# A change to a kernel

A Trainium2 kernel in Tile. Each change is traced through the code before it is run; then its result is given, and at the end why.

## The inputs

From the reference program:

~~~python
D_MODEL = 1024
BATCH = 1
SEQ = 256
DEPTH = 2
GRID_W = 64
CTX_LEN = 256
EPS = 1e-6
POOL_WINDOWS = (2, 4, 8, 16)
POOL_GROUPS = 4
POOL_GROUP_DIM = D_MODEL // 16
POOL_WIDTH = POOL_GROUPS * POOL_GROUP_DIM
SGU_CHUNK = 128
SGU_HEADS = 4
SGU_HEAD_DIM = D_MODEL // 16
SGU_WIDTH = SGU_HEADS * SGU_HEAD_DIM
NA_HEAD_DIM = 64
NA_HEADS = D_MODEL // 128
NA_WIDTH = NA_HEADS * NA_HEAD_DIM
NA_KH = 8
NA_KW = 16
ROPE_THETA = 10000.0
N_BRANCH = 3
D_FF = 4 * D_MODEL
P_END = POOL_WIDTH
U_END = P_END + SGU_WIDTH
VS_END = U_END + SGU_WIDTH
Q_END = VS_END + NA_WIDTH
K_END = Q_END + NA_WIDTH
V_END = K_END + NA_WIDTH
PROJ_COLS = V_END + N_BRANCH * D_MODEL
SPLIT_POINTS = (P_END, U_END, VS_END, Q_END, K_END, V_END)
N_MIXERS = 3
D_FF_2 = 4 * D_MODEL
NORM_EPS = 1e-6
ROPE_BASE = 10000.0
A_HEADS = 8
A_DQK = D_MODEL // (2 * A_HEADS)
A_DV = D_MODEL // A_HEADS
A_CHUNK = 128
A_IN = 2 * A_HEADS * A_DQK + A_HEADS * A_DV + D_MODEL + 4 * A_HEADS
SWA_HEADS = 16
def setup_inputs(seed=0):
    out = dict(first_inputs(seed))
    for name, value in second_inputs(seed + 1).items():
        if name != "x":
            out[name + "_2"] = value
    return out
def setup_inputs(seed=0):
    import zlib
    import numpy as np
    out = dict(_drawn_inputs(seed))
    spreads = {}
    factors = {'na_rpb': 7.042,
     'norm_mix_2': 6.592,
     'norm_ffn_2': 4.599,
     'mlstm_head_norm_2': 8.0,
     'swa_sink_2': 8.0,
     'final_norm_2': 2.797}
    for name, (base, spread) in spreads.items():
        noise = np.random.default_rng([zlib.crc32(name.encode()), seed]).standard_normal(out[name].shape)
        drawn = base * np.exp(spread * noise) if base else spread * noise
        out[name] = jnp.asarray(drawn.astype(out[name].dtype))
    for name, factor in factors.items():
        out[name] = (out[name] * factor).astype(out[name].dtype)
    return out
~~~

## The kernel

This version passes the check below. Parts that the changes do not touch are left out, as marked.

~~~python
import numpy as np
import ml_dtypes
import concourse.bacc as bacc
import concourse.bass as bass
import concourse.tile as tile
from concourse import mybir
from concourse.bass_utils import run_bass_kernel_spmd
F32 = mybir.dt.float32
F32R = mybir.dt.float32r
BF16 = mybir.dt.bfloat16
AF = mybir.ActivationFunctionType
ALU = mybir.AluOpType
AX = mybir.AxisListType
P = 128
D = 1024
KT = 8
T = 512
L = 256
EPS = 1e-6
NEG = -1e30
PAD = 8
LP = L + 2 * PAD
CTX, LAT = 0, 1
class Builder:
    def __init__(self, tc, io, stack):
        self.tc, self.nc, self.io = tc, tc.nc, io
        self.n = 0
        self.pending, self.owed, self.rate = [], 0.0, 0.0
        def pool(name, **kw):
            return stack.enter_context(tc.tile_pool(name=name, **kw))
        self.cp = pool("consts", bufs=1)
        self.xp = pool("xp", bufs=1)
        self.wp = pool("wp", bufs=1)
        self.pp = pool("pp", bufs=1, space=bass.MemoryType.PSUM)
# ... lines 35 to 51 stand in the diff
    def stt(self, out, a, scalar, b, op0, op1):
        return self.nc.vector.scalar_tensor_tensor(out, a, scalar, b, op0, op1)
    def mm(self, out, lhsT, rhs, start=True, stop=True, **kw):
        return self.nc.tensor.matmul(out, lhsT=lhsT, rhs=rhs, start=start, stop=stop, **kw)
    def tr(self, out, in_):
        k = in_.shape[0]
        return self.nc.tensor.transpose(out, in_, self.ident[:k, :k])
    def split(self, src, hi, lo):
        self.act(hi, src)
        self.nc.vector.tensor_sub(lo, src, hi.bitcast(F32))
    def wload(self, ap, kt):
        n = kt * P
        raw = self.wp.tile([P, n], F32, tag="raw", bufs=2, name=self.name("raw"))
        self.nc.sync.dma_start(raw, ap)
        hi = self.wp.tile([P, n], F32R, tag="whi", bufs=3, name=self.name("whi"))
# ... lines 67 to 69 left out
    def mm3(self, out, w, ks, xs, c0, c1):
        hi, lo = w
        last = len(ks) - 1
        for i, k in enumerate(ks):
            xh, xl = xs[i]
# ... lines 75 to 78 left out
    def group(self, tiles, ks_of, xs, cols, evac, mid=None):
        for a, e in cols:
            pss = [self.ps("mm")[:, :e - a] for _ in tiles]
            n = len(xs)
            for i in range(n):
                for ps, (d, w) in zip(pss, tiles):
                    k = ks_of(d)[i]
                    wh, wl = (x[:, k * P:(k + 1) * P] for x in w)
                    xh, xl = (x[:, a:e] for x in xs[i])
# ... lines 88 to 92 left out
            if mid:
                mid()
                mid = None
    def gemm(self, aps, xs, c0, evac, head=0, tail=0, order=(LAT, CTX), mid=None):
        kt, n = len(xs), len(aps)
        by_stream = [(L, T)] if c0 else [(s * L, (s + 1) * L) for s in order]
        i = 0
        while i < n:
            m = head if i == 0 else tail if i == n - tail else 1
            m = max(m, 1)
            tiles = [(i + j, self.wload(aps[i + j], kt)) for j in range(m)]
            last = i + m == n
            self.group(tiles, lambda d: range(kt), xs, by_stream if m > 1 else [(c0, T)], evac,
                       mid if last else None)
            self.drip()
            i += m
    def gemm2(self, aps, xs, c0, evac, tail=0, mid=None):
        n = len(aps)
        for i in range(n - tail):
            w = self.wload(aps[i], 8)
            for j in range(2):
                self.group([(2 * i + j, w)], lambda d: range(4 * (d % 2), 4 * (d % 2) + 4),
                           xs, [(c0, T)], evac)
            self.drip()
        if tail:
            ws = [self.wload(aps[i], 8) for i in range(n - tail, n)]
            for a, e in [(L, T)] if c0 else [(L, T), (0, L)]:
                for i, w in enumerate(ws):
                    for j in range(2):
                        d = 2 * (n - tail + i) + j
                        self.group([(d, w)], lambda d: range(4 * (d % 2), 4 * (d % 2) + 4),
                                   xs, [(a, e)], evac)
                if mid:
                    mid()
                    mid = None
    def load(self, pool, name, shape=None, dt=F32, tag=None):
        src = self.io[name]
# ... lines 130 to 132 left out
    def consts(self):
        nc, cp = self.nc, self.cp
        self.ident = self.load(cp, "ident")
# ... lines 136 to 147 left out
        for b in range(2):
# ... lines 149 to 152 left out
            ct = cp.tile([P, KT, 32], F32, name=f"ct{b}")
            nc.vector.memset(ct, 0.0)
            nc.vector.tensor_scalar_mul(ct[:, :, 0:2], th, 0.5)
            self.cT.append(ct)
        self.mod = [cp.tile([P, 6, KT, 2], F32, name=f"mod{i}") for i in range(4)]
    def mod_units(self, i, groups):
# ... lines 159 to 174 stand in the diff
                self.tr(pt[:, b, :], rows[:, b * P:(b + 1) * P])
            src = pt.rearrange("p b (g c) -> p g b c", g=4)[:, :, :, 0:2]
            bias = self.vec[i][:, 16 + cg * 8:16 + cg * 8 + 8]
            bias = bias.rearrange("p (g b) -> p g b", g=4).unsqueeze(3).to_broadcast([P, 4, 2, 2])
            dst = self.mod[i][:, cg].rearrange("p (g b) c -> p g b c", g=4)
            self.nc.vector.tensor_add(dst, src, bias)
        out = []
        for cg in groups:
            st = []
            out += [((i, cg), (lambda cg=cg, k=k, st=st: unit(cg, k, st))) for k in range(KT)]
        return out
    def drip(self, n=None):
        self.owed += self.rate if n is None else n
        while self.owed >= 1 and self.pending:
            self.owed -= 1
            self.pending.pop(0)[1]()
        self.owed = min(self.owed, 1.0)
    def need(self, i, cg):
        while any(key == (i, cg) for key, _ in self.pending):
            self.pending.pop(0)[1]()
    def scales(self, i, which):
        self.need(i, 3 * which)
        self.need(i, 1 + 3 * which)
        sc = self.mod[i][:, 1 + 3 * which]
        a = self.cp.tile([P, KT, 2], F32, name=f"A{i}_{which}")
        g = self.vec[i][:, 8 * which:8 * which + 8].unsqueeze(2).to_broadcast([P, KT, 2])
        self.stt(a, sc, 1.0, g, ALU.add, ALU.mult)
        return a, self.mod[i][:, 3 * which]
    def rstd_rows(self, src):
# ... lines 204 to 210 stand in the diff
            else:
                nc.vector.tensor_add(acc, acc, sq)
        ps = self.ps("T", (P, 2))
        for j in range(2):
            self.mm(ps[:, j:j + 1], acc[:, j * P:(j + 1) * P], self.mean)
# ... lines 216 to 227 stand in the diff
        c0, c1 = s * L, (s + 1) * L
# ... lines 229 to 241 stand in the diff
                a, b = max(c0, s * L), min(c1, (s + 1) * L)
                if a < b:
# ... lines 244 to 250 stand in the diff
        hid = {}
        def up(q, head=0):
# ... lines 253 to 264 stand in the diff
            self.gemm([w1[4 * q + j] for j in range(4)], xs, c0, evac, head=head)
            hid[q] = hs
        def down(q, **kw):
            self.gemm2([w2[q, d] for d in range(4)], hid.pop(q), c0, self.add_to_h(g2), **kw)
        up(0, head=3)
        for q in range(1, 8):
            up(q)
            down(q - 1)
# ... lines 273 to 284 stand in the diff
        pt = self.ps("T", (P, 4, P))
        for j in range(n):
            self.tr(pt[:, j, :], src[:, c0 + j * P:c0 + (j + 1) * P])
        for j in range(n):
            self.act(dst(c0 // P + j), pt[:, j, :])
    def attend_lat(self, q, k, v, vcol, hb, bias, sink=None):
        nc = self.nc
        outs = []
        for qt in range(2):
            S = self.ps("S")
            self.mm(S, q[hb:hb + 64, L + qt * P:L + (qt + 1) * P], k[hb:hb + 64, :])
# ... lines 296 to 302 stand in the diff
                nc.vector.tensor_scalar_mul(mx[:, 2:3], mx[:, 1:2], -1.0)
            else:
# ... lines 305 to 321 stand in the diff
    def attend_ctx(self, q, k, hb):
        nc = self.nc
        S = self.ps("S", (P, 2, L))
        for qt in range(2):
            self.mm(S[:, qt, :], q[hb:hb + 64, qt * P:(qt + 1) * P], k[hb:hb + 64, :L])
# ... lines 327 to 351 stand in the diff
                for hh in range(2):
                    self.mm(o[64 * hh:64 * hh + 64, qt, :], v[b][:, vcols[hh]:vcols[hh] + 64],
                            pts[hh][qt][:, b, :], start=(b == 0), stop=(b == nb - 1))
        o = o.rearrange("p a b -> p (a b)")
        self.split(o, a[0][:, c0:c0 + L], a[1][:, c0:c0 + L])
def block1(b, ph, l, xs, after):
    nc, io = b.nc, b.io
    c0 = 0 if l == 0 else L
    segs = 2 if l == 0 else 1
    streams = (LAT, CTX)
    swT = b.load(ph, f"swT{l}", tag="swT")
    sgb = b.load(ph, f"sgb{l}", tag="sgb")
    wpl = b.load(ph, f"wpl{l}", tag="wpl")
    if l == 0:
        b.rope1 = b.load(ph, "rope1")
        b.perm1 = b.load(ph, "perm1")
# ... lines 368 to 402 stand in the diff
        for tt in range(2):
            for j in range(2):
                col = t2 * L + tt * P
                b.tr(pt[:, tt, j * P:(j + 1) * P], vs[j][:, col:col + P])
        for tt in range(2):
            st, mv, r = b.sm(6), b.sm(2), b.sm(2)
            nc.vector.bn_stats(st, pt[:, tt, :])
# ... lines 410 to 443 stand in the diff
        add(y[:, :, 2:270], x[:, :, 1:269], x[:, :, 3:271])
# ... lines 445 to 451 stand in the diff
            nc.gpsimd.tensor_mul(t[r0:r1, s0:], sr[r0:r1, :, PAD:PAD + L], ic)
        nc.gpsimd.tensor_sub(t[:, s0:], t[:, s0:], p[:, :, PAD:PAD + L])
        ps = b.ps("mm")[:, c0:]
        b.mm(ps, wpl[:, j, :], t.rearrange("p s t -> p (s t)")[:, c0:])
        hi, lo = br[j][0][:, c0:], br[j][1][:, c0:]
        b.act(hi, ps, scale=pscale[:, j:j + 1])
# ... lines 458 to 469 stand in the diff
        b.pair_out(pts, vt, (2 * j * 64, (2 * j + 1) * 64), a, L)
        if l == 0:
# ... lines 472 to 534 stand in the diff
            return
        b.act(kT[j - 1][:, a:e], ps, scale=0.125)
# ... lines 537 to 565 stand in the diff
        c = slice(j * P, (j + 1) * P)
        nc.vector.tensor_tensor_scan(M[:, c], b.ones[:64], e[:, c], m0[:, j:j + 1],
# ... lines 568 to 584 stand in the diff
    b.mm(pb, b.ones[:64], dg.rearrange("p a b -> p (a b)"))
    bc = ph.tile([P, 2, 4, 64], F32, name="bc")
    b.act(bc.rearrange("p a b c -> p (a b c)"), pb)
    dcol = ph.tile([P, 4, 2, 4], F32, name="dcol")
    for hh in range(2):
        r = slice(64 * hh, 64 * hh + 64)
        nc.vector.tensor_copy(
# ... lines 592 to 598 stand in the diff
        for c in range(4):
# ... lines 600 to 625 stand in the diff
            b.gemm([win[6 + j] for j in range(2)], xs, 0, evac_k)
        b.gemm([win[2 * hf + j] for j in range(2)], xs, 0,
               lambda j, ps, a, e: b.act(qT[j][:, a:e], ps))
        for c in range(4):
            nc.gpsimd.memset(v1[c][:, :, P:P + 1], 1.0)
# ... lines 631 to 641 stand in the diff
                        kw[:, 2 * p:2 * p + 2, :],
                        kt[p][:, c * P:(c + 1) * P].rearrange("p (h d) -> p h d", d=64),
                        cols[:, 1, c, r0:r0 + 2].unsqueeze(2).to_broadcast([P, 2, 64]))
                for p in range(2):
                    pc = b.ps("mm", (P, 129), s="kv")
                    for hh in range(2):
                        b.mm(pc[64 * hh:64 * hh + 64, :], kw[:, 2 * p + hh, :],
                             v1[c][:, 2 * p + hh, :])
                    if j == 0:
                        b.act(Cs[0][:, dr, p, :], pc)
                    else:
                        b.stt(Cs[j][:, dr, p, :], Cs[j - 1][:, dr, p, :],
# ... lines 654 to 660 stand in the diff
            S = b.ps("S", (P, 4, P))
            for c in range(4):
                cc = slice(c * P, (c + 1) * P)
                b.mm(S[:, c, :], kT[j][r, cc], qT[j][r, cc])
            for dr in range(2):
# ... lines 666 to 684 stand in the diff
                nc.vector.tensor_mul(W, W, S)
                for c2 in range(2):
                    pn = b.ps("mm", (P, 2, 129), s="num")
                    for cc in range(2):
                        c = 2 * c2 + cc
                        b.mm(pn[:, cc, :], W[:, c, :], v1[c][:, h4, :],
# ... lines 691 to 700 left out
                    for cc in range(2):
                        dst = hs[2 * c2 + cc][:, h4, :]
                        if dr == 0:
                            b.act(dst, pn[:, cc, :P], scale=dn[:, 4 + cc:5 + cc])
                        else:
                            b.stt(dst, pn[:, cc, :P], dn[:, 4 + cc:5 + cc], dst,
                                  ALU.mult, ALU.add)
# ... lines 708 to 721 stand in the diff
    prj = project(0)
    hs = [heads(0, prj[0], prj[1], prj[3], states(0, prj[2], prj[3]))]
# ... lines 724 to 746 stand in the diff
    rope2 = b.load(ph, "rope2")
    perm2 = b.load(ph, "perm2")
# ... lines 749 to 770 stand in the diff
    b.gemm([win[10 + j] for j in range(2)], xs, 0, evac_v)
# ... lines 772 to 778 stand in the diff
                                    lambda qt: band[:, qt, :], sink[:, 2 * t + hh:2 * t + hh + 1]))
            vc.append((2 * (t // 4) + hh) * 64)
# ... lines 781 to 790 stand in the diff
        b = Builder(tc, io, stack)
        nc = tc.nc
# ... lines 793 to 811 stand in the diff
            b.rate = 0.0
            xs2 = []
# ... lines 814 to 820 stand in the diff
        A, S = xs2.pop()
        R = b.rstd_rows(lambda k: b.h[:, k, L:])
        for k in range(KT):
            hv = b.h[:, k, L:]
            b.stt(hv, hv, b.fin[:, k:k + 1], R, ALU.mult, ALU.mult)
        b.norm(xs2, LAT, A, S)
# ... lines 827 to 840 stand in the diff
    k, n = w.shape
    return w.reshape(k // P, P, n // P, P).transpose(2, 1, 0, 3).reshape(n // P, P, k)
def _pairs(w):
    t = _tiles(w.reshape(-1, 512, D)[0]) if w.shape[0] == 512 else None
    if t is None:
        return np.stack([_pairs(x) for x in w.reshape(-1, 512, D)])
# ... lines 847 to 851 left out
def _rope_tables(first):
    t = np.arange(L)
    r, c = (t // 64).astype(np.float32), (t % 64).astype(np.float32)
    inv = (np.float32(10000.0) ** (-np.arange(16, dtype=np.float32) / 16)).astype(np.float32)
    ang = np.concatenate([r[:, None] * inv, c[:, None] * inv], -1).astype(np.float32)
    cos, sin = np.cos(ang).T, np.sin(ang).T
# ... lines 858 to 864 stand in the diff
        if first:
            src, sg = (j + 1, -1.0) if j % 2 == 0 else (j - 1, 1.0)
        else:
            src, sg = (j + 32, -1.0) if j < 32 else (j - 32, 1.0)
        perm[h + src, i] = sg
    return tab, perm
def _rpb(rpb):
    t = np.arange(L)
    r, c = t // 64, t % 64
    st = np.clip(c - 8, 0, 48)
    ok = (c[None, :] >= st[:, None]) & (c[None, :] < st[:, None] + 16)
    dr = r[None, :] - r[:, None] + 7
    dc = np.clip(c[None, :] - c[:, None] + 15, 0, 30)
    return np.where(ok, rpb[:, dr, dc], np.float32(NEG)).reshape(8, 2, P, L)
def _layout(a):
# ... lines 880 to 893 left out
    for l in range(2):
# ... lines 895 to 907 left out
        wp = np.zeros((P, 2, P), np.float32)
# ... lines 909 to 925 left out
    w = a["mlstm_w_in_2"][0]
    wg = np.zeros((D, P), np.float32)
    for n, o in enumerate((0, 64, 32, 96)):
        wg[:, o:o + 8] = w[:, 3072 + 8 * n:3080 + 8 * n]
# ... lines 930 to 937 stand in the diff
    w = a["swa_w_in_2"][0]
    f["swin"] = _tiles(np.concatenate([w[:, qc], w[:, 1024:]], 1))
    f["swout"] = _tiles(a["swa_w_out_2"][0][qc])
    f["sink"] = np.tile(a["swa_sink_2"][0][order][None, :], (P, 1))
# ... lines 942 to 945 left out
def kernel(**inputs):
    arrays = _layout({n: np.asarray(v) for n, v in inputs.items()})
    nc = bacc.Bacc("TRN2", target_bir_lowering=False, num_devices=1)
    io = {n: nc.dram_tensor(n + "_in", v.shape, mybir.dt.from_np(v.dtype),
                            kind="ExternalInput").ap() for n, v in arrays.items()}
    io["out"] = nc.dram_tensor("out_T", (P, KT, L), F32, kind="ExternalOutput").ap()
# ... lines 952 to 956 left out
~~~

## The check

Each version is built for the chip and then run in the instruction-level simulator with its race detector on. The run must end, and the outputs must be finite and agree with the reference within bounds. A version can fail by a data race, a semaphore race, a deadlock, NaN or inf, wrong values, a read of memory that it has not written, or a refusal by the build. The simulator fills memory that was never written with NaN and refuses most reads of bytes that still belong to an earlier tile. Tile gives a tile its slot at its first write; tiles of one tag take their slots in the order in which the code first writes them, while other ready work may be reordered; a deadlock over slots is found when the kernel is built. The race detector takes semaphore waits and drains, with what follows from them, as order. Queue order serves between TensorE's matmuls and transposes, except in the row-tile case below; on another engine it does not order a compute instruction's write after an earlier compute instruction's read, whatever the distance. It also counts as data races, when nothing orders them, two engines on one PSUM bank and 32-partition quadrant, reads included; two matmuls from different row tiles of one tiling mode into one bank and quadrant; and two Pool instructions in which different Q7 cores both read or both write the same 16 partitions, the cores being counted from each operand's start partition. A wait on an engine's compute instruction covers its earlier compute instructions. Most reads of SBUF or PSUM bytes last written under another tensor's name are refused, padding included.

## Change 1, to the kernel above

~~~diff
--- before.py
+++ after.py
@@ -35,17 +35,15 @@
     def name(self, s):
         self.n += 1
         return f"{s}_{self.n}"
-    def X(self, shape=(P, T), dt=F32, s="x"):
-        return self.xp.tile(list(shape), dt, tag="X", bufs=48, name=self.name(s),
-                            padded_shape=None)
-    def T2(self, shape=(P, T), dt=F32, s="t2"):
-        return self.xp.tile(list(shape), dt, tag="T2", bufs=10, name=self.name(s))
-    def T1(self, shape=(P, L), dt=F32, s="t1"):
-        return self.xp.tile(list(shape), dt, tag="T1", bufs=10, name=self.name(s))
+    SLOTS = {"A": 16, "B": 16, "Y": 8, "G": 2, "Q": 15, "E": 2, "W": 4, "T1": 10}
+    def t(self, tag, shape=(P, T), dt=F32):
+        return self.xp.tile(list(shape), dt, tag=tag, bufs=self.SLOTS[tag], name=self.name(tag))
+    def T1(self, shape=(P, L)):
+        return self.t("T1", shape)
     def sm(self, n, s="sm"):
         return self.xp.tile([P, n], F32, tag="sm", bufs=24, name=self.name(s))
     def ps(self, tag, shape=(P, T), s=None):
-        bufs = {"mm": 3, "S": 2, "T": 2, "md": 1}[tag]
+        bufs = {"mm": 3, "S": 2, "T": 2, "acc": 1}[tag]
         return self.pp.tile(list(shape), F32, tag=tag, bufs=bufs, name=self.name(s or tag))
     def act(self, out, in_, func=AF.Copy, **kw):
         return self.nc.scalar.activation(out, in_, func, **kw)
@@ -159,16 +157,16 @@
         w, ct = self.io[f"wmod{i}"], self.cT[i // 2]
         def unit(cg, k, st):
             if k == 0:
-                st.append(self.ps("md", (P, L)))
+                st.append(self.ps("acc", (P, L)))
             ps = st[0]
-            raw = self.wp.tile([P, 1024], F32, tag="mraw", bufs=2, name=self.name("mraw"))
+            raw = self.wp.tile([P, 1024], F32, tag="mraw", bufs=1, name=self.name("mraw"))
             self.nc.sync.dma_start(raw, w[k * P:(k + 1) * P, cg * 1024:(cg + 1) * 1024])
             for g in range(4):
                 self.mm(ps[32 * g:32 * g + 32, :], ct[:, k, :], raw[:, g * L:(g + 1) * L],
                         start=(k == 0), stop=(k == KT - 1))
             if k < KT - 1:
                 return
-            rows = self.T1(s="mrow")
+            rows = self.T1()
             self.act(rows, ps)
             pt = self.ps("T", (P, 2, P))
             for b in range(2):
@@ -204,7 +202,7 @@
         nc = self.nc
         acc = None
         for k in range(KT):
-            sq = self.T1(s="sq")
+            sq = self.T1()
             self.act(sq, src(k), AF.Square)
             if acc is None:
                 acc = sq
@@ -216,12 +214,12 @@
         v, r = self.sm(2), self.sm(2)
         nc.vector.tensor_scalar(v, ps, EPS, None, ALU.add)
         nc.gpsimd.tensor_tensor(r, v, self.m05[:, :2], ALU.pow)
-        dg = self.T1((P, 2, P), s="dg")
+        dg = self.T1((P, 2, P))
         for j in range(2):
             nc.vector.tensor_scalar_mul(dg[:, j], self.ident, r[:, j:j + 1])
         pr = self.ps("T", (P, L))
         self.mm(pr, self.ones, dg.rearrange("p a b -> p (a b)"))
-        R = self.T1(s="R")
+        R = self.T1()
         self.act(R, pr)
         return R
     def norm(self, xs, s, A, S):
@@ -229,13 +227,13 @@
         R = self.rstd_rows(lambda k: self.h[:, k, c0:c1])
         for k in range(KT):
             xh, xl = xs[k]
-            t = self.T1(s="nt")
+            t = self.T1()
             self.stt(t, self.h[:, k, c0:c1], A[:, k, s:s + 1], R, ALU.mult, ALU.mult)
             self.act(xh[:, c0:c1], t, AF.Identity, bias=S[:, k, s:s + 1])
             self.stt(xl[:, c0:c1], t, S[:, k, s:s + 1], xh[:, c0:c1].bitcast(F32),
                      ALU.add, ALU.subtract)
-    def new_xs(self, n=KT):
-        return [(self.X(dt=F32R, s="xh"), self.X(dt=F32R, s="xl")) for _ in range(n)]
+    def new_xs(self, tag, n=KT):
+        return [(self.t(tag, dt=F32R), self.t(tag, dt=F32R)) for _ in range(n)]
     def add_to_h(self, g):
         def evac(d, ps, c0, c1):
             for s in range(2):
@@ -244,7 +242,7 @@
                     hv = self.h[:, d, a:b]
                     self.stt(hv, ps[:, a - c0:b - c0], g[:, d, s:s + 1], hv, ALU.mult, ALU.add)
         return evac
-    def mlp(self, i, xs, c0, mid=None, before_last=None):
+    def mlp(self, i, xs, c0, tag, mid=None, before_last=None):
         w1, w2 = self.io[f"ff1_{i}"], self.io[f"ff2_{i}"]
         self.need(i, 5)
         g2 = self.mod[i][:, 5]
@@ -253,12 +251,12 @@
             hs = []
             def evac(j, ps, a, b):
                 n = b - a
-                r = self.T2(s="r")[:, :n]
+                r = self.t("Q")[:, :n]
                 self.act(r, ps, AF.Relu)
-                sq = self.T2(s="r2")[:, :n]
+                sq = self.t("Q")[:, :n]
                 self.nc.vector.tensor_mul(sq, r, r)
                 if j == len(hs):
-                    hs.append((self.X(dt=F32R, s="hh"), self.X(dt=F32R, s="hl")))
+                    hs.extend(self.new_xs(tag, 1))
                 hi, lo = hs[j]
                 self.act(hi[:, a:b], r, AF.Square)
                 self.nc.vector.tensor_sub(lo[:, a:b], sq, hi[:, a:b].bitcast(F32))
@@ -273,12 +271,12 @@
         if before_last:
             before_last()
         down(7, tail=3, mid=mid)
-    def rope(self, dst, src, perm, tab, q):
+    def rope(self, dst, src, perm, tab):
         ps = self.ps("T", (P, L))
         self.mm(ps, perm, src)
-        t1, t2 = self.T1(s="ro"), self.T1(s="ro")
-        self.nc.gpsimd.tensor_mul(t1, src, tab[:, 2 * q, :])
-        self.nc.vector.tensor_mul(t2, ps, tab[:, 2 * q + 1, :])
+        t1, t2 = self.T1(), self.T1()
+        self.nc.gpsimd.tensor_mul(t1, src, tab[:, 0, :])
+        self.nc.vector.tensor_mul(t2, ps, tab[:, 1, :])
         self.nc.vector.tensor_add(dst, t1, t2)
     def to_tokens(self, src, dst, c0):
         n = (T - c0) // P
@@ -296,7 +294,7 @@
             mx = self.sm(4)
             nc.vector.reduce_max(mx[:, 0:1], S[:, :L], axis=AX.X)
             ne = L + (1 if sink is not None else 0)
-            Sb = self.T1((P, L + 1), s="Sb")
+            Sb = self.T1((P, L + 1))
             nc.vector.tensor_tensor_reduce(Sb[:, :L], S[:, L:], bias(qt), 1.0, mx[:, 0:1],
                                            ALU.add, ALU.max, mx[:, 1:2])
             if sink is None:
@@ -305,17 +303,17 @@
                 nc.gpsimd.tensor_scalar_add(Sb[:, L:L + 1], sink, 0.0)
                 nc.vector.tensor_scalar(mx[:, 2:3], mx[:, 1:2], sink, -1.0, ALU.max, ALU.mult)
             den = self.sm(3)
-            e = self.T2((P, T + 1), s="pr")
+            e = self.t("E", (P, T + 1))
             self.act(e[:, :L], S[:, :L], AF.Exp, bias=mx[:, 2:3], accum_out=den[:, 0:1])
             self.act(e[:, L:L + ne], Sb[:, :ne], AF.Exp, bias=mx[:, 2:3], accum_out=den[:, 1:2])
             nc.vector.tensor_add(den[:, 2:3], den[:, 0:1], den[:, 1:2])
             nc.vector.reciprocal(den[:, 0:1], den[:, 2:3])
-            pn = self.T2(s="pn")
-            nc.vector.tensor_scalar_mul(pn, e[:, :T], den[:, 0:1])
+            pn = e[:, :T]
+            nc.vector.tensor_scalar_mul(pn, pn, den[:, 0:1])
             pt = self.ps("T", (P, 4, P))
             for b in range(4):
                 self.tr(pt[:, b, :], pn[:, b * P:(b + 1) * P])
-            pT = self.T2((P, 4, P), s="pT")
+            pT = self.t("W", (P, 4, P))
             self.act(pT, pt)
             outs.append(pT)
         return outs
@@ -327,25 +325,24 @@
         mx, den = self.sm(4), self.sm(4)
         nc.vector.reduce_max(mx[:, 0:2], S, axis=AX.X)
         nc.vector.tensor_scalar_mul(mx[:, 2:4], mx[:, 0:2], -1.0)
-        e = self.T2((P, T + 1), s="pr")
+        e = self.t("E", (P, T + 1))
         for qt in range(2):
             self.act(e[:, qt * L:(qt + 1) * L], S[:, qt, :], AF.Exp, bias=mx[:, 2 + qt:3 + qt],
                      accum_out=den[:, qt:qt + 1])
         nc.vector.reciprocal(den[:, 2:4], den[:, 0:2])
-        pn = self.T2((P, 2, L), s="pn")
+        pn = e[:, :T].rearrange("p (a b) -> p a b", a=2)
         for qt in range(2):
-            nc.vector.tensor_scalar_mul(pn[:, qt, :], e[:, qt * L:(qt + 1) * L],
-                                        den[:, 2 + qt:3 + qt])
+            nc.vector.tensor_scalar_mul(pn[:, qt, :], pn[:, qt, :], den[:, 2 + qt:3 + qt])
         outs = []
         pt = self.ps("T", (P, 2, 2, P))
         for qt in range(2):
             for b in range(2):
                 self.tr(pt[:, qt, b, :], pn[:, qt, b * P:(b + 1) * P])
-        pT = self.T2((P, 4, P), s="pT")
+        pT = self.t("W", (P, 4, P))
         self.act(pT, pt.rearrange("p a b c -> p (a b) c"))
         return [pT[:, 0:2, :], pT[:, 2:4, :]]
     def pair_out(self, pts, v, vcols, a, c0):
-        o = self.ps("mm", (P, 2, P), s="pv")
+        o = self.ps("acc", (P, 2, P), s="pv")
         nb = pts[0][0].shape[1]
         for qt in range(2):
             for b in range(nb):
@@ -368,35 +365,42 @@
         b.icnt = b.load(ph, "icnt")
     pscale = b.vec[l][:, 64:66]
     win = io[f"win{l}"]
-    kT = [b.X(s="kT") for _ in range(4)]
-    qT = [b.X(s="qT") for _ in range(4)]
-    vt = [b.X(s="v") for _ in range(4)]
+    kq = [b.t("Q") for _ in range(8)]
+    kT, qT = kq[0::2], kq[1::2]
+    vt = [b.t("Q") for _ in range(4)]
     def evac_k(j, ps, a, e):
         if a < L:
             b.act(kT[j][:, :L], ps[:, :L - a])
         if e > L:
-            t = b.T1(s="kx")
+            t = b.T1()
             b.act(t, ps[:, max(L - a, 0):])
-            b.rope(kT[j][:, L:], t, b.perm1, b.rope1, 1)
+            b.rope(kT[j][:, L:], t, b.perm1, b.rope1)
     def evac_q(j, ps, a, e):
         if a < L:
             b.act(qT[j][:, :L], ps[:, :L - a], scale=0.125)
-        t = b.T1(s="qx")
-        b.act(t, ps[:, max(L - a, 0):])
-        b.rope(qT[j][:, L:], t, b.perm1, b.rope1, 0)
+        t = b.T1()
+        b.act(t, ps[:, max(L - a, 0):], scale=0.125)
+        b.rope(qT[j][:, L:], t, b.perm1, b.rope1)
     def evac_v(j, ps, a, e):
-        t = b.T2(s="vT")
+        t = b.t("G")
         b.act(t[:, a:e], ps)
         b.to_tokens(t, lambda i: vt[i][:, j * P:(j + 1) * P], a)
     b.gemm([win[10 + j] for j in range(4)], xs, 0, evac_k, head=3, order=streams)
+    pads = [b.t("Y", (P, 2, LP)) for _ in range(2)]
+    def evac_p(j, ps, a, e):
+        for s in range(c0 // L, 2):
+            nc.gpsimd.memset(pads[j][:, s, :PAD], 0.0)
+            nc.gpsimd.memset(pads[j][:, s, PAD + L:], 0.0)
+        b.act(pads[j][:, c0 // L:, PAD:PAD + L], ps.rearrange("p (s t) -> p s t", t=L))
+    b.gemm([win[j] for j in range(2)], xs, c0, evac_p)
+    vs = [b.t("B") for _ in range(2)]
+    b.gemm([win[4 + j] for j in range(2)], xs, c0,
+           lambda j, ps, a, e: b.act(vs[j][:, a:e], ps))
+    u = [b.t("B") for _ in range(2)]
+    b.gemm([win[2 + j] for j in range(2)], xs, c0,
+           lambda j, ps, a, e: b.act(u[j][:, a:e], ps))
     b.gemm([win[14 + j] for j in range(4)], xs, 0, evac_v)
     b.gemm([win[6 + j] for j in range(4)], xs, c0, evac_q)
-    vs = [b.T2(s="vs") for _ in range(2)]
-    b.gemm([win[4 + j] for j in range(2)], xs, c0,
-           lambda j, ps, a, e: b.act(vs[j][:, a:e], ps))
-    u = [b.X(s="u") for _ in range(2)]
-    b.gemm([win[2 + j] for j in range(2)], xs, c0,
-           lambda j, ps, a, e: b.act(u[j][:, a:e], ps))
     vn = {}
     for t2 in range(c0 // L, 2):
         pt = b.ps("T", (P, 2, L))
@@ -410,34 +414,27 @@
             nc.vector.bn_aggr(mv, st)
             nc.vector.tensor_scalar(r[:, 0:1], mv[:, 1:2], EPS, None, ALU.add)
             nc.gpsimd.tensor_tensor(r[:, 1:2], r[:, 0:1], b.m05[:, :1], ALU.pow)
-            t = b.T1(s="vn")
+            t = b.T1()
             nc.vector.tensor_scalar(t, pt[:, tt, :], mv[:, 0:1], r[:, 1:2], ALU.subtract, ALU.mult)
             vn[2 * t2 + tt] = t
-    br = b.new_xs(4)
+    br = b.new_xs("B", 4)
     for j in range(2):
         pm = b.ps("mm", (P, 4, P))
         for c in sorted(vn):
             for hh in range(2):
                 hd = 2 * j + hh
                 b.mm(pm[64 * hh:64 * hh + 64, c, :], vn[c][:, hd * 64:(hd + 1) * 64], swT[:, hd, :])
-        t = b.T2((P, 4, P), s="mx")
+        t = b.t("B", (P, 4, P))
         f = c0 // P
         nc.vector.tensor_add(t[:, f:, :], pm[:, f:, :],
                              sgb[:, j, :].unsqueeze(1).to_broadcast([P, 4 - f, P]))
         t = t.rearrange("p a b -> p (a b)")[:, c0:]
         nc.gpsimd.tensor_mul(t, t, u[j][:, c0:])
         b.split(t, br[2 + j][0][:, c0:], br[2 + j][1][:, c0:])
-    pads = [b.X((P, 2, LP), s="pad") for _ in range(2)]
-    def evac_p(j, ps, a, e):
-        for s in range(c0 // L, 2):
-            nc.gpsimd.memset(pads[j][:, s, :PAD], 0.0)
-            nc.gpsimd.memset(pads[j][:, s, PAD + L:], 0.0)
-        b.act(pads[j][:, c0 // L:, PAD:PAD + L], ps.rearrange("p (s t) -> p s t", t=L))
-    b.gemm([win[j] for j in range(2)], xs, c0, evac_p)
     for j in range(2):
         s0 = c0 // L
         p = pads[j][:, s0:]
-        lev = [b.X((P, 2, LP), s="lv") for _ in range(2)]
+        lev = [b.t("Y", (P, 2, LP)) for _ in range(2)]
         x, y = lev[0][:, s0:], lev[1][:, s0:]
         add = nc.gpsimd.tensor_add
         add(x[:, :, 1:272], p[:, :, 0:271], p[:, :, 1:272])
@@ -445,7 +442,7 @@
         if j == 1:
             add(x[:, :, 4:268], y[:, :, 2:266], y[:, :, 6:270])
             add(y[:, :, 8:264], x[:, :, 4:260], x[:, :, 12:268])
-        t = b.T2((P, 2, L), s="pl")
+        t = b.t("B", (P, 2, L))
         for half, sr in ((0, x), (1, y)):
             r0, r1 = 64 * half, 64 * half + 64
             ic = b.icnt[r0:r1, j, :].unsqueeze(1).to_broadcast([64, segs, L])
@@ -458,12 +455,12 @@
         b.stt(lo, ps, pscale[:, j:j + 1], hi.bitcast(F32), ALU.mult, ALU.subtract)
     at = []
     for j in range(4):
-        a = (b.X(dt=F32R, s="ah"), b.X(dt=F32R, s="al"))
+        a = b.new_xs("Q", 1)[0]
         pts = []
         for hh in range(2):
             hd = 2 * j + hh
             def bias(qt, hd=hd):
-                t = b.T1(s="bias")
+                t = b.T1()
                 nc.sync.dma_start(t, io[f"rpb{l}"][hd, qt])
                 return t
             pts.append(b.attend_lat(qT[j], kT[j], vt, hd * 64, 64 * hh, bias))
@@ -472,63 +469,67 @@
             pts = [b.attend_ctx(qT[j], kT[j], 64 * hh) for hh in range(2)]
             b.pair_out(pts, vt, (2 * j * 64, (2 * j + 1) * 64), a, 0)
         at.append(a)
-    y = [b.X(s="y") for _ in range(8)]
+    y = [b.t("Y") for _ in range(8)]
     n = T - c0
     def gate(col, dst):
         b.gemm([win[col]], xs, c0, lambda j, ps, a, e: b.act(dst, ps, AF.Tanh, scale=0.5))
+    b.rate, rate = 0.0, b.rate
     for d2 in range(4):
-        tt = []
-        for d in (2 * d2, 2 * d2 + 1):
-            tp, tg = b.T2(s="tp")[:, :n], b.T2(s="tg")[:, :n]
-            gate(18 + d, tp)
-            gate(26 + d, tg)
-            tt.append((tp, tg))
+        ds = (2 * d2, 2 * d2 + 1)
+        gs = [b.t("G") for _ in range(2)]
+        for j, d in enumerate(ds):
+            gate(18 + d, y[d][:, c0:])
+            gate(26 + d, gs[j][:, c0:])
         w = b.wload(io[f"wps{l}"][d2], 8)
-        for j, (tp, tg) in enumerate(tt):
-            yd = y[2 * d2 + j][:, c0:]
+        for j, d in enumerate(ds):
+            yd, tg = y[d][:, c0:], gs[j][:, c0:]
             ps = b.ps("mm")[:, :n]
             b.mm3(ps, w, range(4 * j, 4 * j + 2), br[0:2], c0, T)
-            b.stt(yd, tp, 1.0, ps, ALU.add, ALU.mult)
+            b.stt(yd, yd, 1.0, ps, ALU.add, ALU.mult)
             ps = b.ps("mm")[:, :n]
             b.mm3(ps, w, range(4 * j + 2, 4 * j + 4), br[2:4], c0, T)
             b.stt(tg, tg, 1.0, ps, ALU.add, ALU.mult)
             nc.gpsimd.tensor_add(yd, yd, tg)
-    ga = [b.X(s="ga") for _ in range(8)]
-    for d in range(8):
-        gate(34 + d, ga[d][:, c0:])
-    ys = b.new_xs()
-    def evac_a(d, ps, a, e):
-        t = b.T2(s="ya")[:, :n]
-        b.stt(t, ga[d][:, c0:], 1.0, ps, ALU.add, ALU.mult)
-        nc.gpsimd.tensor_add(t, t, y[d][:, c0:])
-        b.split(t, ys[d][0][:, c0:], ys[d][1][:, c0:])
-    b.gemm2([io[f"wao{l}"][d] for d in range(4)], at, c0, evac_a)
+    b.rate = rate
+    ys = b.new_xs("B")
+    for d2 in range(4):
+        ds = (2 * d2, 2 * d2 + 1)
+        ga = [b.t("G") for _ in range(2)]
+        for j, d in enumerate(ds):
+            gate(34 + d, ga[j][:, c0:])
+        def evac_a(j, ps, a, e):
+            d, t = ds[j], ga[j][:, c0:]
+            b.stt(t, t, 1.0, ps, ALU.add, ALU.mult)
+            nc.gpsimd.tensor_add(t, t, y[d][:, c0:])
+            b.split(t, ys[d][0][:, c0:], ys[d][1][:, c0:])
+        b.gemm2([io[f"wao{l}"][d2]], at, c0, evac_a)
     b.need(l, 2)
     g1 = b.cp.tile([P, KT, 2], F32, name=f"g1_{l}")
     nc.vector.tensor_scalar_mul(g1, b.mod[l][:, 2], 0.5)
     A, S = b.scales(l, 1)
-    xs = b.new_xs()
+    xs = b.new_xs("A")
     b.gemm([io[f"wo{l}"][d] for d in range(8)], ys, c0, b.add_to_h(g1), tail=3,
            mid=lambda: b.norm(xs, LAT, A, S))
     if l == 0:
         b.norm(xs, CTX, A, S)
     b.drip(4)
-    b.mlp(l, xs, c0, **after)
+    b.mlp(l, xs, c0, "B", **after)
 def block2_mlstm(b, ph, xs, after):
     nc, io = b.nc, b.io
     i = 2
     streams = (CTX, LAT)
     mask = b.load(ph, "cmask", dt=BF16)
-    identr = ph.tile([P, P], F32R, name="identr")
-    nc.vector.tensor_copy(identr, b.ident)
+    pick = ph.tile([P, 64], F32R, name="pick")
+    nc.vector.tensor_add(pick, b.ident[:, :64], b.ident[:, 64:])
     identb = ph.tile([P, P], BF16, name="identb")
     nc.vector.tensor_copy(identb, b.ident)
     win = io["mwin"]
     gb = b.vec[i][:, 64:65]
     hn = b.cp.tile([P, 8], F32, name="hn")
     nc.vector.tensor_scalar_mul(hn, b.vec[i][:, 65:73], 0.5)
-    gs = b.X(s="gates")
-    kT, qT, kt = ([b.X(s=n) for _ in range(2)] for n in ("kT", "qT", "kt"))
+    gs = b.t("G")
+    kT, qT, kt = ([b.t("Q") for _ in range(2)] for _ in range(3))
+    v1 = [b.t("Q", (P, 4, 129)) for _ in range(4)]
     def evac_first(j, ps, a, e):
         if j == 0:
             b.act(gs[:, a:e], ps, AF.Identity, bias=gb)
@@ -537,29 +538,29 @@
         if e == T:
             b.to_tokens(kT[j - 1], lambda c: kt[j - 1][:, c * P:(c + 1) * P], 0)
     b.gemm([win[24], win[4], win[5]], xs, 0, evac_first, head=3, order=streams)
-    first = kT, qT, kt
+    first = kT, qT, kt, v1
     def back(t):
         return t.rearrange("p (s t) -> p s t", s=2)[:, :, ::-1]
     def fore(t):
         return t.rearrange("p (s t) -> p s t", s=2)
     chunk = ((0, 1, 2, 3), (1, 0, 3, 2))
-    def row(s, dt=F32):
-        return b.T2((64, T), dt, s=s)
-    ax = b.T2(s="ax")
+    def row(tag):
+        return b.t(tag, (64, T))
+    ax = b.t("E")
     b.stt(ax[64:], gs[64:], -1.0, gs[64:], ALU.mult, ALU.min)
     b.act(ax[64:], ax[64:], AF.Exp)
     b.act(ax[64:], ax[64:], AF.Ln, bias=b.ones[64:, 0:1])
-    lf = row("lf")
+    lf = row("E")
     b.stt(lf[0:32], gs[64:96], 0.0, ax[64:96], ALU.min, ALU.subtract)
     b.stt(fore(lf[32:64]), back(gs[96:128]), 0.0, back(ax[96:128]), ALU.min, ALU.subtract)
-    bt, e = row("bt"), row("e")
+    bt, e = row("W"), row("W")
     for j in range(4):
         c = slice(j * P, (j + 1) * P)
         nc.vector.tensor_tensor_scan(bt[:, c], b.ones[:64], lf[:, c], 0.0, ALU.mult, ALU.add)
     nc.vector.tensor_sub(e[0:32], gs[0:32], bt[0:32])
     nc.vector.tensor_copy(fore(e[32:64]), back(gs[32:64]))
     nc.vector.tensor_sub(e[32:64], e[32:64], bt[32:64])
-    M = row("M")
+    M = row("W")
     m0 = ph.tile([64, 5], F32, name="m0")
     nc.vector.memset(m0, 0.0)
     for j in range(4):
@@ -568,17 +569,16 @@
                                      ALU.mult, ALU.max)
         nc.vector.tensor_add(m0[:, j + 1:j + 2], bt[:, (j + 1) * P - 1:(j + 1) * P],
                              M[:, (j + 1) * P - 1:(j + 1) * P])
-    nh = b.X((64, T), F32R, s="nh")
-    nl = b.X((64, T), F32R, s="nl")
-    b.act(nh, M, scale=-1.0)
-    b.stt(nl, M, -1.0, nh.bitcast(F32), ALU.mult, ALU.subtract)
+    nM = ph.tile([P, T], F32R, name="nM")
+    b.act(nM[:64], M, scale=-1.0)
+    b.stt(nM[64:], M, -1.0, nM[:64].bitcast(F32), ALU.mult, ALU.subtract)
     nml = ph.tile([64, 4], F32, name="nml")
     nc.vector.tensor_scalar_mul(nml, M.rearrange("p (j t) -> p j t", t=P)[:, :, P - 1], -1.0)
     md = ph.tile([64, 2, 4], F32, name="md")
     nc.vector.tensor_copy(md[:, 0], m0[:, 0:4])
     nc.vector.tensor_add(md[:, 1], m0[:, 0:4], nml)
     b.act(md[:, 1], md[:, 1], AF.Exp)
-    dg = b.T2((64, 8, 64), s="dg")
+    dg = b.t("E", (64, 8, 64))
     nc.vector.tensor_mul(dg, b.ident[:64, :64].unsqueeze(1).to_broadcast([64, 8, 64]),
                          md.rearrange("p a b -> p (a b)").unsqueeze(2).to_broadcast([64, 8, 64]))
     pb = b.ps("T")
@@ -592,7 +592,7 @@
             dcol[r], bc[r, 1].rearrange("p j (g a b) -> p j g a b", g=2, b=2)[:, :, :, 0:4, hh])
     cols = ph.tile([P, 3, 4, 64], F32, name="cols")
     def to_cols(src, n):
-        nat = row("nat")
+        nat = row("E")
         nc.vector.tensor_copy(nat[0:32], src[0:32])
         nc.vector.tensor_copy(fore(nat[32:64]), back(src[32:64]))
         pt = b.ps("T", (P, 4, 64))
@@ -600,26 +600,29 @@
             b.tr(pt[:, c, :], nat[:, c * P:(c + 1) * P])
         b.act(cols[:, n], pt)
     to_cols(e, 0)
-    ws = row("ws")
+    ws = row("W")
     nc.vector.memset(ws[:, 3 * P:], 0.0)
     for j in range(3):
         c = slice(j * P, (j + 1) * P)
         b.act(ws[:, c], e[:, c], AF.Exp, bias=nml[:, j:j + 1])
     to_cols(ws, 1)
-    mt = row("mt")
+    mt = bt
     nc.vector.tensor_add(mt, bt, M)
     b.act(mt, mt, AF.Exp, scale=-1.0)
     to_cols(mt, 2)
     def project(hf):
-        kT, qT, kt = first if hf == 0 else ([b.X(s=n) for _ in range(2)]
-                                            for n in ("kT", "qT", "kt"))
-        v1 = [b.X((P, 4, 129), s="v1") for _ in range(4)]
+        if hf == 0:
+            kT, qT, kt, v1 = first
+        else:
+            kT, qT = ([b.t("Y") for _ in range(2)] for _ in range(2))
+            kt = [b.t("Q") for _ in range(2)]
+            v1 = [b.t("Y", (P, 4, 129)) for _ in range(4)]
         def evac_k(j, ps, a, e):
             b.act(kT[j][:, a:e], ps, scale=0.125)
             if e == T:
                 b.to_tokens(kT[j], lambda c: kt[j][:, c * P:(c + 1) * P], 0)
         def evac_v(j, ps, a, e):
-            t = b.T2(s="vT")
+            t = b.t("G")
             b.act(t, ps)
             b.to_tokens(t, lambda c: v1[c][:, j, 0:P], 0)
         if hf:
@@ -631,11 +634,11 @@
         b.gemm([win[8 + 4 * hf + j] for j in range(4)], xs, 0, evac_v)
         return kT, qT, kt, v1
     def states(hf, kt, v1):
-        Cs = [b.X((P, 2, 2, 129), s="C") for _ in range(3)]
+        Cs = [b.t("Q", (P, 2, 2, 129)) for _ in range(3)]
         for dr in range(2):
             for j in range(3):
                 c = chunk[dr][j]
-                kw = b.T1((P, 4, 64), s="kw")
+                kw = b.T1((P, 4, 64))
                 for p in range(2):
                     r0 = 32 * dr + 4 * hf + 2 * p
                     nc.gpsimd.tensor_mul(
@@ -654,7 +657,7 @@
                               dcol[:, j, dr, 2 * hf + p:2 * hf + p + 1], pc, ALU.mult, ALU.add)
         return Cs
     def heads(hf, kT, qT, v1, Cs):
-        hs = [b.X((P, 4, P), s="hs") for _ in range(4)]
+        hs = [b.t("B", (P, 4, P)) for _ in range(4)]
         for h4 in range(4):
             hd, j, hb = 4 * hf + h4, h4 // 2, 64 * (h4 % 2)
             r = slice(hb, hb + 64)
@@ -666,19 +669,16 @@
                 rr = 32 * dr + hd
                 step = chunk[dr]
                 pm = b.ps("T")
-                sel = identr[:64, rr:rr + 1].to_broadcast([64, P])
-                fl = (fore, back)[dr]
-                b.mm(pm, sel, fl(nh), start=True, stop=False)
-                b.mm(pm, sel, fl(nl), start=False, stop=True)
-                qs = b.T2(s="qs")
+                b.mm(pm, pick[:, rr:rr + 1].to_broadcast([P, P]), (fore, back)[dr](nM))
+                qs = b.t("E")
                 for c in range(4):
                     if step[c]:
                         cc = slice(c * P, (c + 1) * P)
                         b.act(qs[r, cc], pm[r, cc], AF.Exp, bias=bc[r, 0, step[c], rr:rr + 1])
                 for cc in ((slice(P, T),), (slice(0, P), slice(2 * P, T)))[dr]:
                     nc.vector.tensor_mul(qs[r, cc], qs[r, cc], qT[j][r, cc])
-                b.mm(pm, identb, mask[:, dr, :], start=False, stop=True, skip_group_check=True)
-                W = b.T2((P, 4, P), s="W")
+                b.mm(pm, identb, mask[:, dr, :].unsqueeze(1).to_broadcast([P, 4, P]), start=False, stop=True, skip_group_check=True)
+                W = b.t("W", (P, 4, P))
                 for c in range(4):
                     b.act(W[:, c, :], pm[:, c * P:(c + 1) * P], AF.Exp,
                           bias=cols[:, 0, c, rr:rr + 1])
@@ -708,14 +708,14 @@
         for c in range(4):
             ss, rs = b.sm(4), b.sm(8)
             for h4 in range(4):
-                jk = b.T1((P, P), s="jk")
+                jk = b.T1((P, P))
                 b.act(jk, hs[c][:, h4, :], AF.Square, accum_out=ss[:, h4:h4 + 1])
             nc.vector.tensor_scalar(rs[:, 0:4], ss, 1.0 / P, EPS, ALU.mult, ALU.add)
             nc.gpsimd.tensor_tensor(rs[:, 4:8], rs[:, 0:4], b.m05[:, :4], ALU.pow)
             nc.vector.tensor_mul(hs[c], hs[c], rs[:, 4:8].unsqueeze(2).to_broadcast([P, 4, P]))
         return hs
     def gates_out():
-        go = [b.X(s="go") for _ in range(8)]
+        go = [b.t("B") for _ in range(8)]
         b.gemm([win[16 + j] for j in range(8)], xs, 0,
                lambda j, ps, a, e: b.act(go[j][:, a:e], ps, AF.Tanh, scale=0.5))
         return go
@@ -724,23 +724,23 @@
     prj = project(1)
     hs.append(heads(1, prj[0], prj[1], prj[3], states(1, prj[2], prj[3])))
     go = gates_out()
-    ys = b.new_xs()
+    ys = b.new_xs("A")
     for hd in range(8):
         pt = b.ps("S")
         for c in range(4):
             b.tr(pt[:, c * P:(c + 1) * P], hs[hd // 4][c][:, hd % 4, :])
-        t = b.T2(s="yt")
+        t = b.t("E")
         b.stt(t, go[hd], 1.0, pt, ALU.add, ALU.mult)
         b.act(ys[hd][0], t, scale=hn[:, hd:hd + 1])
         b.stt(ys[hd][1], t, hn[:, hd:hd + 1], ys[hd][0].bitcast(F32), ALU.mult, ALU.subtract)
     b.need(i, 2)
     A, S = b.scales(i, 1)
-    xs = b.new_xs()
+    xs = b.new_xs("B")
     b.gemm([io["mwout"][d] for d in range(8)], ys, 0, b.add_to_h(b.mod[i][:, 2]), tail=3,
            mid=lambda: b.norm(xs, LAT, A, S))
     b.norm(xs, CTX, A, S)
     b.drip(4)
-    b.mlp(i, xs, 0, **after)
+    b.mlp(i, xs, 0, "A", **after)
 def block2_swa(b, ph, xs):
     nc, io = b.nc, b.io
     i = 3
@@ -749,22 +749,22 @@
     band = b.load(ph, "band")
     sink = b.load(ph, "sink")
     win = io["swin"]
-    qT = [b.X(s="qT") for _ in range(8)]
-    kT = [b.X(s="kT") for _ in range(2)]
-    vt = [b.X((P, L), s="v") for _ in range(4)]
+    qT = [b.t("Q") for _ in range(8)]
+    kT = [b.t("Q") for _ in range(2)]
+    vt = [b.t("Q", (P, L)) for _ in range(4)]
     def evac_k(j, ps, a, e):
         if a < L:
             b.act(kT[j][:, :L], ps[:, :L - a])
         if e > L:
-            t = b.T1(s="kx")
+            t = b.T1()
             b.act(t, ps[:, max(L - a, 0):])
-            b.rope(kT[j][:, L:], t, perm2, rope2, 1)
+            b.rope(kT[j][:, L:], t, perm2, rope2)
     def evac_q(j, ps, a, e):
-        t = b.T1(s="qx")
-        b.act(t, ps)
-        b.rope(qT[j][:, L:], t, perm2, rope2, 0)
+        t = b.T1()
+        b.act(t, ps, scale=0.125)
+        b.rope(qT[j][:, L:], t, perm2, rope2)
     def evac_v(j, ps, a, e):
-        t = b.T2(s="vT")
+        t = b.t("G")
         b.act(t[:, a:e], ps)
         b.to_tokens(t, lambda c: vt[c][:, j * P:(j + 1) * P], a)
     b.gemm([win[8 + j] for j in range(2)], xs, 0, evac_k, head=2)
@@ -772,7 +772,7 @@
     b.gemm([win[j] for j in range(8)], xs, L, evac_q)
     at = []
     for t in range(8):
-        a = (b.X(dt=F32R, s="ah"), b.X(dt=F32R, s="al"))
+        a = b.new_xs("A", 1)[0]
         pts, vc = [], []
         for hh in range(2):
             pts.append(b.attend_lat(qT[t], kT[t // 4], vt, 0, 64 * hh,
@@ -781,10 +781,10 @@
         b.pair_out(pts, vt, vc, a, L)
         at.append(a)
     A, S = b.scales(i, 1)
-    xs = b.new_xs()
+    xs = b.new_xs("B")
     b.gemm([io["swout"][d] for d in range(8)], at, L, b.add_to_h(b.mod[i][:, 2]))
     b.norm(xs, LAT, A, S)
-    b.mlp(i, xs, L)
+    b.mlp(i, xs, L, "A")
 def build(tc, io):
     from contextlib import ExitStack
     with ExitStack() as stack:
@@ -793,19 +793,19 @@
         b.consts()
         b.pending = [u for i in range(4) for u in b.mod_units(i, range(6))]
         A, S = b.scales(0, 0)
-        xs = b.new_xs()
+        xs = b.new_xs("A")
         for s in (LAT, CTX):
             b.norm(xs, s, A, S)
         b.rate = 1.0
-        def follow(i):
+        def follow(i, tag):
             st = {}
             def mid():
                 st["AS"] = b.scales(i, 0)
-                st["xs"] = b.new_xs()
+                st["xs"] = b.new_xs(tag)
                 b.norm(st["xs"], LAT, *st["AS"])
             return st, mid
         with tc.tile_pool(name="b1", bufs=1) as ph:
-            st, mid = follow(1)
+            st, mid = follow(1, "A")
             block1(b, ph, 0, xs, dict(mid=mid))
             b.norm(st["xs"], CTX, *st["AS"])
             b.drip(4)
@@ -814,7 +814,7 @@
             def own_context():
                 nc.sync.dma_start(b.h[:, :, :L], io["ctx2T"])
                 A, S = b.scales(2, 0)
-                xs2.extend(b.new_xs())
+                xs2.extend(b.new_xs("A"))
                 b.norm(xs2, CTX, A, S)
                 xs2.append((A, S))
             block1(b, ph, 1, st["xs"], dict(before_last=own_context))
@@ -827,14 +827,14 @@
         b.drip(8)
         b.rate = 0.6
         with tc.tile_pool(name="b2", bufs=1) as ph:
-            st, mid = follow(3)
+            st, mid = follow(3, "B")
             block2_mlstm(b, ph, xs2, dict(mid=mid))
             b.norm(st["xs"], CTX, *st["AS"])
         with tc.tile_pool(name="b3", bufs=1) as ph:
             block2_swa(b, ph, st["xs"])
         R = b.rstd_rows(lambda k: b.h[:, k, L:])
         for k in range(KT):
-            t = b.T1(s="out")
+            t = b.T1()
             b.stt(t, b.h[:, k, L:], b.fin[:, 8 + k:9 + k], R, ALU.mult, ALU.mult)
             nc.sync.dma_start(io["out"][:, k, :], t)
 def _tiles(w):
@@ -858,7 +858,7 @@
     f = np.arange(64)
     idx = f // 2 if first else f % 32
     c1, s1 = np.tile(cos[idx], (2, 1)), np.tile(sin[idx], (2, 1))
-    tab = np.stack([c1 / 8, s1 / 8, c1, s1], 1).astype(np.float32)
+    tab = np.stack([c1, s1], 1).astype(np.float32)
     perm = np.zeros((P, P), np.float32)
     for i in range(P):
         h, j = i // 64 * 64, i % 64
@@ -930,8 +930,7 @@
     f["mwin"] = _tiles(np.concatenate([w[:, :3072], wg], 1))
     f["mwout"] = _tiles(a["mlstm_w_out_2"][0])
     s, t = np.arange(P)[:, None], np.arange(P)[None, :]
-    cm = np.stack([np.tile(np.where(s <= t, 0.0, NEG), (1, 4)),
-                   np.tile(np.where(s >= t, 0.0, NEG), (1, 4))], 1)
+    cm = np.stack([np.where(s <= t, 0.0, NEG), np.where(s >= t, 0.0, NEG)], 1)
     f["cmask"] = cm.astype(ml_dtypes.bfloat16)
     order = [hd for t in range(8) for hd in ((t % 4) + 8 * (t // 4), (t % 4) + 4 + 8 * (t // 4))]
     qc = np.concatenate([np.arange(hd * 64, hd * 64 + 64) for hd in order])
~~~

### Trace

1. Hunks in order.
- Allocators: `X`(48), `T2`(10) give way to tags A16, B16, Y8, G2, Q15, E2, W4 and T1 10. PSUM `md` is renamed `acc`, 1 slot.
- `mod_units`: `acc`; `mraw` goes from 2 slots to 1.
- `rstd_rows`, `norm`: names only. `new_xs(tag)`.
- `mlp`: `r`, `sq` on Q; hidden pairs on `tag`.
- `rope`: table of 2 rows; 0.125 moves into `evac_q`.
- Attention: `e` on E, scaled in place; `pT` on W; `pair_out` output on `acc`.
- `block1`: Q, G, Y, B tags; gemms reordered; gates written in place; `rate` zeroed in the first gate loop; `wao` interleaved with gates.
- mLSTM: `pick`, stacked `nM`, one selector matmul, broadcast mask, `mt = bt`, tags.
- `block2_swa`, `build`: tags. Host: `tab`, `cm` shrunk.

2. SBUF bytes per partition. A 16×2048=32768; B 32768; Y 8×2176=17408; G 4096; Q 15×2064=30960; E 2×2052≈4128; W 8192; T1 10×1028≈10300. The sum is about 140.6 KB. Before, X was 48×2176=104448, T2 about 20.6 KB and T1 10.3 KB, about 135 KB. `mraw` saves 4096, the rope tables and mask shrink, and `nM` adds 2048. Growth is small. PSUM stays at 3+2+2+1=8 banks.

3. Q in `block1`. First writes follow `evac_k`, `evac_v`, `evac_q`: kT0-3, vt0-3, qT0-3, so 12 slots. Pair `a` for j=0 takes 13 and 14. Pair j=1 takes 15 and needs one more; kT0 and qT0 are finished after j=0, which frees two. j=2 has kT1, qT1 free as well, and j=3 likewise. The mlp's `r`, `sq` come after `at` is consumed. Q suffices.

4. B and Y in `block1`. B holds vs 2, u 2, `t`(j=0), br[2] pair, `t`(j=1), br[3] pair: 10. The pool `t` twice and br[0], br[1] make 16. `ys` needs 16 later, after `mm3` has read `br` in the first gate loop. Y holds pads 2 and lev 4; `y` takes 8 once those end, and they do not depend on `y`. No cycle here.

5. G with `wload`. In the first gate loop, gs0 and gs1 are written and consumed by `stt(tg, tg, …)` in the same d2. In the second, ga0 and ga1 are written and `evac_a` reads them in the same d2. Two slots serve. In `evac_a`, `gemm2` with one ap gives d=0,1, which `ds[j]` maps, and `ks` is `4*(d%2)`, as before.

6. `acc` shared between mod units and `pair_out`. Is a mod group left open across a `pair_out`? An open group's remaining matmuls sit later in code than `o`'s first write. `o` waits for the slot, and the group's release needs those later units. Those units depend only on `mraw`, T1 and PSUM `T`. Count the drips in l=0, where `rate`=1 and `scales(0,0)` has drained groups 0 and 1. `evac_k` with head=3 gives 2 drips, then 2+2+2, then 4, then 4: 16 in all, which is exactly groups 2 and 3. No group is open at attention. The second gate loop drips 8+4=12, `scales(0,1)` closes group 4, the `wo` gemm drips 6, `drip(4)` adds 4 (group 5 and 2 units of layer 1), and `need` in `follow` closes groups. Whether `b.rate = 0.0` takes effect before `block1` l=1 rests on lines partly left out; it stands before that call. After `scales(1,0)`, the last `down` has no drip after `mid`, and `b.drip(4)` in `build` opens group (1,2) with 4 of 8 units.

7. That open group meets `pair_out` in l=1. `b.drip(4)` is followed directly by `b.rate = 0.0` (the hunk's context ends at `b.drip(4)`, line 811, and line 812 is `b.rate = 0.0`). The mlp of l=0 drips about 32+32 units at rate 1, so step 6 understated progress. After `drip(4)` in `block1`, 2 units of (1,0) are done. The ups give 2+28=30 drips and the downs give 7×4+1=29, 59 in all, making 61 units: layer 1's 48 and 13 of layer 2. `b.drip(4)` makes 17: groups (2,0) and (2,1) complete, and unit k=0 of (2,2) is issued. Recount of the earlier part: the second gate loop runs 8 gate gemms plus 4 `gemm2` drips, 12, which is group 4 and half of group 5. `need(0,4)` pops nothing. `wo` with tail=3 drips 5+1=6: group 5 ends and 2 units of (1,0) are issued. `drip(4)` makes 6, not 2. The total is then 6+59+4=69, which is 48+21: group (2,2) has 5 of 8 units issued.

8. Follow it. With `rate`=0, `block1` l=1 drips nothing before attention; `owed` is 0 after whole-number drips. The `acc` tile of (2,2) was written first at k=0 and holds the single slot. Units k=5..7 are issued at `b.drip(4)` before `mlp` of l=1, later in code than `pair_out`. They need an `mraw` slot (free, own tag) and `ct`. The final unit needs a T1 slot for `rows`, and T1 tiles are first written in code order. `rows` therefore follows every T1 between, among them the attention `bias` and `Sb` tiles of all four j, and the `norm` tiles in `wo`'s `mid`. Those `sq` tiles read `h` after `add_to_h(g1)`, which needs `ys`, which needs `at`, which needs `o` in `pair_out`. `o` waits for the `acc` slot, whose release needs `self.act(rows, ps)`. The cycle closes: `o` → release of the (2,2) tile → `rows` first write → earlier T1 writes in `norm` → `wo` gemm → `at` → `o`. Under the old code `o` used `mm`, so an open `md` group cost nothing. The body of `gemm2` and the drip sites are printed, so the count of 69 rests on visible lines.

9. A and B across blocks. `own_context` allocates `xs2` on A while `xs` (A, 16) is live. All ups are issued before `before_last`, so A frees. `st["xs"]` likewise. In the mlp, hid[q] and hid[q-1] take 16 of B. In `block2_swa`, `st["xs"]` is on B and is released after the projections; `at` takes 16 of A, new `xs` takes B, and hidden tiles take A. These fit.

10. mLSTM tags. Q: 6+4, Cs 3, second kt 2 makes 15, and the second Cs reuse freed slots. W: bt, e, M, ws fill 4, and all end before `heads`. E: ax, lf, then dg, nat in turn. B: hs 8 and go 8. No shortage.

11. New operands. `pick[p, r]` is 1 at p=r and p=64+r, so the matmul sums hi and lo of `nM`. Both halves are written. `stt(nM[64:], M, …, nM[:64])` has both inputs starting at partition 0. The mask broadcast repeats 128 columns four times, as the old tile did. The scale 0.125 is linear through rope.

12. Weighing. The values appear preserved, and the SBUF tags fit. The one fault is the partly issued group (2,2) holding the only `acc` slot across `pair_out` of l=1. It depends on the drip count, 69, not being a multiple of 8, and it is independent of schedule. The forecast is a slot deadlock found at build.

Verdict before the run: it deadlocks (chance of passing: 17 in 100).

### Result

The version deadlocked.

~~~text
DeadlockException: Deadlock detected!
Tile mraw_2424_12344 (needed by I-12345, InstDMACopy from kernel.py::163) is waiting for a slot of tag 'mraw' of pool 'wp' (bufs=1); all of that tag's slots are held by mraw_1933_9799.
Tile pv_1567_7943 (needed by I-7944, InstMatmult from kernel.py::53) is waiting for a slot of tag 'acc' of pool 'pp' (bufs=1); all of that tag's slots are held by acc_1281_6612.
Tile W_1577_7985 (needed by I-7986, InstActivation from kernel.py::49) is waiting for a slot of tag 'W' of pool 'xp' (bufs=4); all of that tag's slots are held by W_1542_7872, W_1550_7895, W_1558_7918, W_1566_7941.
Tile T_1592_8026 (needed by I-8027, InstMatmult from kernel.py::56) is waiting for a slot of tag 'T' of pool 'pp' (bufs=2); all of that tag's slots are held by T_1576_7980, T_1584_8003.
Tile S_1621_8123 (needed by I-8124, InstMatmult from kernel.py::53) is waiting for a slot of tag 'S' of pool 'pp' (bufs=2); all of that tag's slots are held by S_1605_8077, S_1613_8100.
Tile E_1610_8087 (needed by I-8088, InstActivation from kernel.py::49) is waiting for a slot of tag 'E' of pool 'xp' (bufs=2); all of that tag's slots are held by E_1591_8020, E_1599_8043.
Tile whi_1823_9179 (needed by I-9181, InstActivation from kernel.py::49) is waiting for a slot of tag 'whi' of pool 'wp' (bufs=3); all of that tag's slots are held by whi_1808_9073, whi_1815_9115, whi_1819_9147.
Tile raw_1833_9251 (needed by I-9252, InstDMACopy from kernel.py::63) is waiting for a slot of tag 'raw' of pool 'wp' (bufs=2); all of that tag's slots are held by raw_1822_9177, raw_1829_9219.
If the tiles on a line above must be live at the same time, raise bufs= for their tag or give some of them another tag.
  line 951, in kernel: with tile.TileContext(nc) as tc:
~~~

## Trying a fix

Steps 7 and 8 found it. `pv_1567_7943`, in `pair_out`, waits for the single `acc` slot held by `acc_1281_6612`, the mod tile of group (2,2) with 5 of 8 units issued. `mraw_1933_9799` and `mraw_2424_12344` belong to units queued behind it. An open group must end before `o` is written.

~~~diff
--- before.py
+++ after.py
@@ -188,4 +188,7 @@
             self.pending.pop(0)[1]()
         self.owed = min(self.owed, 1.0)
+    def close(self):
+        while len(self.pending) % KT:
+            self.pending.pop(0)[1]()
     def need(self, i, cg):
         while any(key == (i, cg) for key, _ in self.pending):
@@ -343,4 +346,5 @@
         return [pT[:, 0:2, :], pT[:, 2:4, :]]
     def pair_out(self, pts, v, vcols, a, c0):
+        self.close()
         o = self.ps("acc", (P, 2, P), s="pv")
         nb = pts[0][0].shape[1]
~~~

`pending` starts as whole groups of `KT` units, so a length divisible by 8 means that no group is open. `close` issues the three units of (2,2) before the first `o` of `block1` l=1, and guards the other `pair_out` calls. `rows` then precedes the later T1 writes, and one `acc` slot serves. No slot is added. The risk is a second fault in the retagged mLSTM or SWA parts, which the deadlock hid. Chance of passing: 80 in 100.

The patched version passed the check.

The run confirms that closing the open group before `o` ends the deadlock, and that the retagging hid no second fault; the patched version was not run on a chip. This cures the fault. No part of the change is lost: three units move ahead of the first `pair_out` of l=1. In l=0 and in `block2_swa` the count leaves no group open, so `close` issues nothing there, and no other place needs mending.

## Why change 1 failed

`acc` has one slot, and `mod_units` holds it across the 8 units of a group. In the earlier kernel the tag (`md`) served the mod groups alone and `o` used `mm`, so a half-issued group blocked nobody. The slot frees only after `self.act(rows, ps)`. By Tile's rule, tiles of one tag are first written in code order, so `rows` follows attention's `Sb` tiles on T1. The message does not name that link; it is likely.

On a chip. The build stops while the instructions are being ordered, so no program exists and nothing reaches a chip.

The trace in hindsight. Step 8 decided it, on step 7's final count of 69, which holds.

Step 6, "group 5 and 2 units of layer 1": it is 6 units. "`scales(0,1)` closes group 4": the 12 drips had closed it. "opens group (1,2) with 4 of 8 units": it is (2,2) with 5. "`need` in `follow` closes groups": the drips had already issued (1,0) and (1,1), so it pops nothing. "rests on lines partly left out": the lines of `build` up to `b.rate = 0.0` are all printed, and step 7 reads them.

Step 7, "making 61 units" and "makes 17": 65 and 21, corrected within the step.

Step 8 closed the cycle through `norm`; the message points to a nearer block inside attention, where the W, T, E and S tags are all full behind `o`.

Step 12's "one fault" is borne out by the run of the patched version, but the step never counted to `block2_swa`. In the failing version 33 + 4 + 59 (99 drips at 0.6) = 96, all the units of layers 2 and 3, so nothing is pending at its attention.

To carry over. When a change puts a second user on a one-slot pool tag whose tile is filled by units dripped across the code, count the units issued before each first write of the new user, and check that no group is left half issued there whose remaining units wait, by data or by the write order of another tag, on the new user.
